# A change to a kernel

A Trainium2 kernel in Tile. Each change is traced through the code before it is run; then its result is given, and at the end why.

## The inputs

From the reference program:

~~~python
D_MODEL = 1024
BATCH = 1
SEQ = 256
DEPTH = 1
DA_HEADS = 8
DA_HEAD_DIM = 64
DA_V_DIM = 2 * DA_HEAD_DIM
DA_QK_W = DA_HEADS * 2 * DA_HEAD_DIM
DA_V_W = DA_HEADS * DA_V_DIM
Q_BLOCK = 128
DIL_PAIRS = ((128, 1), (512, 4), (2048, 16))
DIL_HEADS_PER_GROUP = 4
DIL_HEADS = DIL_HEADS_PER_GROUP * len(DIL_PAIRS)
DIL_HEAD_DIM = 64
DIL_W = DIL_HEADS * DIL_HEAD_DIM
DIL_OUT_W = DIL_HEADS_PER_GROUP * DIL_HEAD_DIM
N_BRANCH = 2
IN_COLS = 2 * DA_QK_W + DA_V_W + 3 * DIL_W + N_BRANCH * D_MODEL
ROPE_THETA = 500000.0
ROT_DIM = 16
D_FF = 2816
EPS = 1e-6
NEG = -1e30
N_META = 16
D_HY = 512
HY_GROUPS = 8
HY_SHORT = 3
HY_EMB = 33
HY_BANDS = (HY_EMB - 1) // 2
HY_FFN = 64
HY_TARGET = 1e-2
HY_DECAY_HI = 0.3
HY_DECAY_LO = 1.5
D_RG = 1024
RG_HEADS = 8
RG_HEAD_DIM = D_RG // RG_HEADS
RG_CONV = 4
RG_C = 8.0
PEER_HEADS = 8
N_KEYS = 128
N_EXPERTS = N_KEYS * N_KEYS
D_KEY = 256
D_HALF = D_KEY // 2
PEER_TOPK = 16
PEER_CHUNK = 16
D_IN = 3 * D_HY + 2 * D_RG + 2 * D_MODEL
def setup_inputs(seed=0):
    out = dict(first_inputs(seed))
    for name, value in second_inputs(seed + 1).items():
        if name != "x":
            out[name + "_2"] = value
    return out
def setup_inputs(seed=0):
    import zlib
    import numpy as np
    out = dict(_drawn_inputs(seed))
    spreads = {}
    factors = {'g_final_2': 8.287,
     'g_mix_2': 2.815,
     'b_gate_2': 7.675,
     'hy_conv_b_2': 2.895,
     'hy_b1_2': 2.889,
     'hy_freq_2': 8.0,
     'rg_gate_b_2': 27.47,
     'g_ffn_2': 30.728,
     'rg_conv_b_2': 6.03}
    for name, (base, spread) in spreads.items():
        noise = np.random.default_rng([zlib.crc32(name.encode()), seed]).standard_normal(out[name].shape)
        drawn = base * np.exp(spread * noise) if base else spread * noise
        out[name] = __import__('jax').numpy.asarray(drawn.astype(out[name].dtype))
    for name, factor in factors.items():
        out[name] = (out[name] * factor).astype(out[name].dtype)
    return out
~~~

## The kernel

This version passes the check below. Parts that the changes do not touch are left out, as marked.

~~~python
import math
from contextlib import ExitStack
from itertools import chain
import numpy as np
import concourse.bass as bass
from concourse import mybir
from concourse._compat import with_exitstack
F32 = mybir.dt.float32
F32R = mybir.dt.float32r
BF16 = mybir.dt.bfloat16
I32 = mybir.dt.int32
U32 = mybir.dt.uint32
AF = mybir.ActivationFunctionType
ALU = mybir.AluOpType
AX = mybir.AxisListType
PSUM = bass.MemoryType.PSUM
D = 1024
T = 256
META = 16
L = T + META
NFF = 22
EPS = 1e-6
NEG = -1e30
THETA = 500000.0
LAG = 6
HALVES = (slice(0, 512), slice(512, 1024))
FREE_ACC, FREE_MM = ("tr", "tr", "acc", "acc"), ("tr", "tr", "mm", "mm")
DA_SCALE = 0.125
LAM_INIT = 0.8 - 0.6 * math.exp(-0.3 * 0)
TC = ((0, 91), (91, 91), (182, 90))
NF = L + 1
FC = 91
RAW, NH, NL, AHEAD = 3, 4, 4, 4
MAGIC = 12582912.0
INV2PI = float(np.float32(1.0 / (2.0 * math.pi)))
TWO_PI = 2.0 * math.pi
PI_A = float(np.float32(6.28125))
PI_B = float(np.float32(TWO_PI - 6.28125))
PI_C = float(np.float32(TWO_PI - 6.28125 - float(np.float32(TWO_PI - 6.28125))))
PRE1, PREM, PRE2, MIX, FFN = range(5)
POST1, POSTM, POST2, FINAL = range(4)
def _col_blocks(w, nk, per):
    k, c = w.shape
    a = w.reshape(nk, 128, c // (128 * per), per, 128).transpose(2, 1, 3, 0, 4)
    return a.reshape(-1, 128, 1024)
def _row_blocks(w):
    return w.reshape(-1, 128, 1024)
def _ffn_stream(w_gu, w_down):
    gu = _col_blocks(w_gu, 8, 1)
    dn = _row_blocks(w_down)
    out = []
    for j in range(NFF):
        out += [gu[j], gu[NFF + j]]
        if j:
            out.append(dn[j - 1])
    out.append(dn[NFF - 1])
    return out
GATES_A = 2
MIX_ORDER = [(0, 0), (0, 1), (0, 2), (1, 0), (1, 1), (1, 2)]
# ... lines 60 to 94 left out
COLS = {}
def _columns(a):
    parts = []
    n = 0
    def put(name, x):
        nonlocal n
        COLS[name] = n
        n += x.shape[1]
        parts.append(x.astype(np.float32, copy=False))
    def chan(x):
        return np.ascontiguousarray(x.reshape(-1, 128).T)
    def pad(x):
        return np.concatenate([x, np.zeros((128 - x.shape[0], x.shape[1]), np.float32)], axis=0)
# ... lines 108 to 127 left out
def _constants():
# ... lines 129 to 142 left out
    for win, dil in ((128, 1), (512, 4), (2048, 16)):
        ok = ((q - k) % dil == 0) & (np.abs(q - k) <= win // 2)
        masks.append(np.where(ok, 0.0, NEG))
    mk = np.stack(masks).reshape(3, 2, 128, T).transpose(2, 0, 1, 3)
    c["masks"] = np.ascontiguousarray(mk).astype(ml_dtypes.bfloat16)
# ... lines 148 to 176 left out
def host_layout(a):
# ... lines 178 to 188 left out
    d["skip"] = a["hy_skip_2"]
    d["gate_w"] = np.ascontiguousarray(a["rg_gate_w_2"][0].reshape(32, 128, 128).transpose(1, 0, 2))
    d["keys"] = np.ascontiguousarray(a["peer_keys_2"][0].reshape(16, 128, 128).transpose(2, 0, 1))
    d.update(_constants())
    return d
class Stream:
    def __init__(self, nc, pool, srcs):
        self.nc, self.pool = nc, pool
        self.src = [s[i] for s in srcs for i in range(s.shape[0])]
        self.raw, self.out = {}, {}
        self.loaded = self.done = self.used = 0
        self.pool_every = 0
    def load_to(self, n):
        while self.loaded < min(n, len(self.src)):
            t = self.pool.tile([128, 1024], F32, tag="raw", name="raw", bufs=RAW)
            self.nc.sync.dma_start(t, self.src[self.loaded])
            self.raw[self.loaded] = t
            self.loaded += 1
    def split_to(self, n):
        nc = self.nc
        while self.done < min(n, len(self.src)):
# ... lines 210 to 212 left out
            h = self.pool.tile([128, 1024], F32R, tag="wh", name="wh", bufs=NH)
            lo = self.pool.tile([128, 1024], F32R, tag="wl", name="wl", bufs=NL)
            nc.scalar.copy(h, raw)
            eng = nc.gpsimd if self.pool_every and i % self.pool_every == 0 else nc.vector
            eng.tensor_tensor(lo, raw, h.bitcast(F32), op=ALU.subtract)
            self.out[i] = (h, lo)
            self.done += 1
            self.load_to(i + 1 + RAW)
    def next(self, ahead=AHEAD):
        i = self.used
        self.used += 1
        self.split_to(i + ahead)
        return self.out.pop(i)
class Pump:
    def __init__(self):
        self.active = []
    def add(self, gen):
        self.active.append(gen)
    def step(self):
        for g in list(self.active):
            try:
                next(g)
            except StopIteration:
                self.active.remove(g)
    def drain(self):
        while self.active:
            self.step()
@with_exitstack
def body(ctx, tc, a, o, upto=99):
    nc = tc.nc
    ctx.enter_context(tc.manual_schedule())
    P0 = ctx.enter_context(tc.tile_pool(name="p0", bufs=1))
    PS = ctx.enter_context(tc.tile_pool(name="ps", bufs=1, space=PSUM))
    ws = Stream(nc, P0, [a["ws"], a["us"], a["vs"]])
    pump = Pump()
    def psum(tag):
        return PS.tile([128, 512], F32, tag=tag, name=tag, bufs={"mm": 2, "acc": 3, "od": 1, "tr": 2}[tag])
    def accs():
        return [psum("acc"), psum("acc"), psum("acc"), psum("od")]
    def cols(name, i=0, n=1):
        k = COLS[name] + i
        return col_t[:, k:k + n]
    def mm3(out, lh, ll, rh, rl, start, stop):
        nc.tensor.matmul(out, lh, rh, start=start, stop=False)
        nc.tensor.matmul(out, lh, rl, start=False, stop=False)
        nc.tensor.matmul(out, ll, rh, start=False, stop=stop)
    def gemm_w(out, w, xs, nk=8, base=0):
        h, lo = w
        for n in range(nk):
            sl = slice((base + n) * 128, (base + n + 1) * 128)
            mm3(out, h[:, sl], lo[:, sl], xs[0][n], xs[1][n], n == 0, n == nk - 1)
    def gemm_rows(acc, w, xh, xl, start, stop):
        h, lo = w
        for tt in range(2):
            ts_ = slice(tt * 128, tt * 128 + 128)
            for hf in range(2):
                cs = slice(hf * 512, hf * 512 + 512)
                mm3(acc[2 * tt + hf], xh[:, ts_], xl[:, ts_], h[:, cs], lo[:, cs], start, stop)
    def split(h, lo, src, eng=None):
        nc.scalar.copy(h, src)
        (eng or nc.vector).tensor_tensor(lo, src, h.bitcast(F32), op=ALU.subtract)
    xctx = ctx.enter_context(ExitStack())
    PX = xctx.enter_context(tc.tile_pool(name="px", bufs=1))
    ident = P0.tile([128, 128], F32, name="ident")
    col_t = P0.tile([128, a["cols"].shape[1]], F32, name="col_t")
    nhalf = P0.tile([128, 16], F32, name="nhalf")
    hT = P0.tile([128, 8, L], F32R, tag="hT", name="hT")
    lT = P0.tile([128, 8, L], F32R, tag="lT", name="lT")
    x = PX.tile([128, 2, D], F32, name="x")
# ... lines 282 to 287 left out
    def gain(i, pool):
        g = pool.tile([128, D], F32, tag="gain", name="gain", bufs=1)
        nc.gpsimd.dma_start(g, a["gains"][i:i + 1, :].to_broadcast([128, D]))
        return g
    xs_all = ([hT[:, k, :] for k in range(8)], [lT[:, k, :] for k in range(8)])
    xs_x = ([hT[:, k, META:L] for k in range(8)], [lT[:, k, META:L] for k in range(8)])
    def inv_root(r, s, eps):
        p, n = r.shape
        nc.gpsimd.tensor_scalar(r, s, eps, None, op0=ALU.add)
        nc.gpsimd.tensor_tensor(r, r, nhalf[:p, :n], op=ALU.pow)
    def row_sum(pool, src, p=128):
        sq = pool.tile([128, D], F32, tag="junk", name="junk", bufs=1)
        r = pool.tile([128, 1], F32, tag="rstd", name="rstd", bufs=4)
        nc.scalar.activation(sq[:p], src, AF.Square, scale=1.0 / 32.0, accum_out=r[:p])
        return r[:p]
    def finish(acc, ops):
        for n, i in ((0, 0), (0, 1), (0, 2), (1, 0), (1, 1), (0, 3), (1, 2), (1, 3)):
            (h, lo), xh, xl = ops[n]
            ts_, cs = slice(i // 2 * 128, i // 2 * 128 + 128), slice(i % 2 * 512, i % 2 * 512 + 512)
            mm3(acc[i], xh[:, ts_], xl[:, ts_], h[:, cs], lo[:, cs], False, n == 1)
    def half_sums(pool, src, factor=1.0, junk=None):
        sq = pool.tile([128, D], F32, tag="junk", name="junk", bufs=1) if junk is None else junk
        ss = pool.tile([128, 2], F32, tag="ssq2", name="ssq2", bufs=2)
        for hf, sl in enumerate(HALVES):
            nc.scalar.activation(sq[:, sl], src(sl), AF.Square, scale=1.0 / (32.0 * factor), accum_out=ss[:, hf:hf + 1])
        return ss
    def rstd(pool, ss, factor=1.0):
        r = pool.tile([128, 1], F32, tag="rstd", name="rstd", bufs=4)
        nc.gpsimd.tensor_scalar(r, ss[:, 0:1], ss[:, 1:2], EPS / (factor * factor), op0=ALU.add, op1=ALU.add)
        nc.gpsimd.tensor_tensor(r, r, nhalf[:, :1], op=ALU.pow)
        return r
    def residual(pool, acc, g, factor):
# ... lines 320 to 325 left out
        for tt in range(2):
            ss.append(half_sums(pool, lambda sl: acc[2 * tt + sl.start // 512], factor))
            ys.append(pool.tile([128, D], F32, tag="xn", name="xn", bufs=2))
        for tt in range(2):
# ... lines 330 to 334 left out
    def norm_x(pool, gi, tags, early=lambda: None):
        ss = [half_sums(pool, lambda sl: x[:, tt, sl]) for tt in range(2)]
        pts = [psum(t) for t in tags]
        for tt in range(2):
            r = rstd(pool, ss[tt])
            y = pool.tile([128, D], F32, tag="xn", name="xn", bufs=2)
# ... lines 341 to 349 left out
    def evac_norm(src, k, gi, c0, n):
        h, lo = hT[:, k, c0:c0 + n], lT[:, k, c0:c0 + n]
        g = cols("g_pre", gi * 8 + k)
        nc.scalar.activation(h, src, AF.Copy, scale=g)
        nc.vector.scalar_tensor_tensor(lo, src, g, h.bitcast(F32), op0=ALU.mult, op1=ALU.subtract)
    def norm_meta(pool, gi):
        meta = pool.tile([META, D], F32, name="meta")
# ... lines 357 to 371 left out
    def ffn(pool, gpost, gi, tags):
        acc = accs()
        hs = {}
        def down(j):
            ah, al = hs.pop(j)
            gemm_rows(acc, ws.next(), ah, al, j == 0, j == NFF - 1)
        for j in range(NFF):
# ... lines 379 to 381 left out
            s = pool.tile([128, T], F32, tag="silu", name="silu", bufs=2)
            nc.scalar.activation(s, pt[:, :T], AF.Silu)
            av = pool.tile([128, T], F32, tag="av", name="av", bufs=2)
            nc.vector.tensor_tensor(av, s, pt[:, T:], op=ALU.mult)
            ah = pool.tile([128, T], F32R, tag="ah", name="ah", bufs=3)
            al = pool.tile([128, T], F32R, tag="al", name="al", bufs=3)
# ... lines 388 to 396 left out
    def dump():
        for tt in range(2):
            nc.sync.dma_start(o[tt * 128:(tt + 1) * 128, :], x[:, tt, :])
    def range_reduce(pool, out, arg, shift, shape):
        k = pool.tile(shape, F32, tag="rr_k", name="rr_k", bufs=1)
        nc.vector.tensor_scalar(k, arg, INV2PI, shift / TWO_PI, op0=ALU.mult, op1=ALU.add)
        nc.vector.tensor_scalar(k, k, MAGIC, None, op0=ALU.add)
        nc.vector.tensor_scalar(k, k, -MAGIC, None, op0=ALU.add)
        nc.vector.scalar_tensor_tensor(out, k, -PI_A, arg, op0=ALU.mult, op1=ALU.add)
        nc.vector.scalar_tensor_tensor(out, k, -PI_B, out, op0=ALU.mult, op1=ALU.add)
        nc.vector.scalar_tensor_tensor(out, k, -PI_C, out, op0=ALU.mult, op1=ALU.add)
        if shift:
            nc.vector.tensor_scalar(out, out, shift, None, op0=ALU.add)
        nc.vector.tensor_scalar(out, out, 3.1415925, -3.1415925, op0=ALU.min, op1=ALU.max)
    mctx = ctx.enter_context(ExitStack())
    MC = mctx.enter_context(tc.tile_pool(name="mc", bufs=1))
    swapm = MC.tile([128, 128], F32, name="swapm")
    identb = MC.tile([128, 128], BF16, name="identb")
    masks = MC.tile([128, 3, 2, T], BF16, name="masks")
    posi = MC.tile([128, T], I32, name="posi")
    ropeC = MC.tile([128, T], F32, name="ropeC")
    ropeS = MC.tile([128, T], F32, name="ropeS")
    ones = MC.tile([64, 128], F32, name="ones")
    lprod = MC.tile([64, 2], F32, name="lprod")
    lexp = MC.tile([128, 2], F32, name="lexp")
    nlam = MC.tile([128, 1], F32, name="nlam")
    def mixer_tables(FP):
# ... lines 424 to 427 left out
        ang = FP.tile([128, T], F32, name="ang")
# ... lines 429 to 448 left out
    def first_splits():
        ws.pool_every = 2
        ws.split_to(2)
        ws.pool_every = 0
    with tc.tile_pool(name="ffn1", bufs=1) as FP:
# ... lines 454 to 458 left out
    with tc.tile_pool(name="mix", bufs=1) as MP:
        va = MP.tile([128, 2, D], F32, tag="va", name="va")
        ov = MP.tile([128, 2, 8, 128], F32, name="ov")
        oaH = MP.tile([128, 8, T], F32R, name="oaH")
        oaL = MP.tile([128, 8, T], F32R, name="oaL")
        vz = MP.tile([128, 2, 12, 128], F32, name="vz")
        kdiag = [MP.tile([128, 2, T], F32, name=f"kdiag{i}") for i in range(3)]
# ... lines 466 to 469 left out
        acc = accs()
        for k in range(8):
            gemm_rows(acc, ws.next(), hT[:, k, META:L], lT[:, k, META:L], k == 0, k == 7)
        for tt in range(2):
            for hf in range(2):
                sl = slice(hf * 512, hf * 512 + 512)
                if hf:
                    nc.scalar.copy(va[:, tt, sl], acc[2 * tt + hf])
                else:
                    nc.vector.tensor_copy(va[:, tt, sl], acc[2 * tt + hf])
        def qk_block(tag):
            pt = psum("mm")
            gemm_w(pt[:, :T], ws.next(), xs_x)
            t = MP.tile([128, T], F32, tag=tag, name=tag, bufs=2)
            nc.scalar.copy(t, pt[:, :T])
            return t
        def rope_pair(qs, ks, res):
# ... lines 487 to 493 left out
            m2 = MP.tile([128, 2, T], F32, tag="m2", name="m2", bufs=1)
            nc.vector.tensor_tensor(m2, sw.rearrange("p (a t) -> p a t", a=2),
                                    ropeS[:, None, :].to_broadcast([128, 2, T]), op=ALU.mult)
            qr = MP.tile([128, T], F32, tag="qr", name="qr", bufs=2)
# ... lines 498 to 500 left out
            for c in range(2):
                ps_ = slice(c * 64, c * 64 + 64)
                nc.vector.tensor_tensor(kd[ps_, c, :], ks[ps_], m2[ps_, 1], op=ALU.add)
            res.append((qr, kd))
            yield
        def scores(qr, kd, mask):
            out = []
            for qt in range(2):
                sc = psum("acc")
                if mask is not None:
                    nc.tensor.matmul(sc, identb, masks[:, mask, qt][:, None, :].to_broadcast([128, 2, T]),
                                     start=True, stop=False)
                nc.tensor.matmul(sc, qr[:, qt * 128:qt * 128 + 128], kd.rearrange("p a t -> p (a t)"),
                                 start=mask is None, stop=True)
                out.append(sc.rearrange("p (a t) -> p a t", a=2))
            return out
        def exps(sc, e, mx, nb, ls):
            for qt in range(2):
                nc.vector.tensor_reduce(mx[:, qt, :], sc[qt], axis=AX.X, op=ALU.max)
                nc.vector.tensor_scalar(nb[:, qt, :], mx[:, qt, :], -DA_SCALE, None, op0=ALU.mult)
                for c in range(2):
                    nc.scalar.activation(e[:, qt, c, :], sc[qt][:, c, :], AF.Exp, bias=nb[:, qt, c:c + 1],
                                         scale=DA_SCALE, accum_out=ls[:, qt, c:c + 1])
        def transpose4(src):
            pt = psum("tr")
            v = pt.rearrange("p (k q) -> p k q", k=2)
            for qt in range(2):
                for kc in range(2):
                    nc.tensor.transpose(v[:, kc, qt * 128:qt * 128 + 128],
                                        src[:, qt, kc * 128:kc * 128 + 128], ident)
            return v
        def diff_head(h, qs, ks):
# ... lines 533 to 537 left out
            e = MP.tile([128, 2, 2, T], F32, tag="e", name="e", bufs=2)
            mx = MP.tile([128, 2, 2], F32, tag="mx", name="mx", bufs=2)
            nb = MP.tile([128, 2, 2], F32, tag="nb", name="nb", bufs=2)
            ls = MP.tile([128, 2, 2], F32, tag="ls", name="ls", bufs=2)
# ... lines 542 to 552 left out
            aT = MP.tile([128, 2, T], F32, tag="aT", name="aT", bufs=2)
# ... lines 554 to 561 left out
            nc.vector.tensor_copy(ov[:, :, h, :], pv[:, :T].rearrange("p (q e) -> p q e", q=2))
            heads_done.append(h)
        heads_done = []
        lock = []
        def subln():
            while len(heads_done) < 8:
                yield
            sq = MP.tile([128, 2, 8, 128], F32, tag="big", name="sq", bufs=1)
            ss = MP.tile([128, 2, 8], F32, name="ss")
# ... lines 571 to 580 left out
            for c in range(4):
                sl = (slice(None), c // 2, slice(4 * (c % 2), 4 * (c % 2) + 4))
                nc.gpsimd.tensor_tensor(ov[sl], ov[sl], ss[sl][:, :, None].to_broadcast([128, 4, 128]), op=ALU.mult)
                yield
            while lock[:1] != [0]:
                yield
            for i in range(4):
# ... lines 588 to 606 left out
        odH = MP.tile([128, 2, T], F32R, name="odH")
        odL = MP.tile([128, 2, T], F32R, name="odL")
        dl = {}
        def dil_scores(s, g, qs, ks):
# ... lines 611 to 616 left out
            if g == 0:
                dl[s] = (MP.tile([128, 3, 2, 2, T], F32, tag="big2", name="ed", bufs=1),
                         MP.tile([128, 3, 2, 2], F32, tag="mxd", name="mxd", bufs=2),
                         MP.tile([128, 3, 2, 2], F32, tag="nbd", name="nbd", bufs=2),
                         MP.tile([128, 3, 2, 2], F32, tag="lsd", name="lsd", bufs=2))
# ... lines 622 to 626 left out
            m = MP.tile([128, 2, 2], F32, tag="md", name="md", bufs=2)
# ... lines 628 to 636 left out
            for gg in range(3):
                for c in range(2):
                    for qt in range(2):
                        eng = nc.vector if qt else nc.gpsimd
                        eng.tensor_scalar(e[:, gg, qt, c, :], e[:, gg, qt, c, :], mx[:, gg, qt, c:c + 1],
                                          None, op0=ALU.mult)
                yield
            yield
            while s and lock[:1] != [2]:
                yield
            od = psum("od")
            vs, es = {}, {}
            for n in range(8):
                if 1 <= n <= 6:
                    es[n - 1] = MP.tile([128, 2, T], F32, tag="eT", name="eT", bufs=2)
# ... lines 652 to 664 left out
        def gate_blocks(c0, c1):
            if not sg:
                sg.extend(MP.tile([128, 8, T], F32, tag=t, name=f"sg_{t}") for t in ("va", "big"))
            for c in range(c0, c1):
                for i in range(2):
                    pt = psum("mm")
                    gemm_w(pt[:, :T], ws.next(), xs_x)
                    if i:
                        nc.scalar.copy(sg[i][:, c, :], pt[:, :T])
                    else:
                        nc.vector.tensor_copy(sg[i][:, c, :], pt[:, :T])
                    pump.step()
# ... lines 677 to 699 left out
                        nc.scalar.copy(dst[:, :, :, c, c * 64:c * 64 + 64], pv[:, :, :, c, :])
                gate_blocks(0, GATES_A)
        gate_blocks(GATES_A, 8)
        nc.scalar.activation(sg[0], sg[0], AF.Sigmoid)
        nc.scalar.activation(sg[1], sg[1], AF.Sigmoid)
        oxs = ([oaH[:, k, :] for k in range(8)], [oaL[:, k, :] for k in range(8)])
        dxs = ([odH[:, k, :] for k in range(2)], [odL[:, k, :] for k in range(2)])
        ws.pool_every = 2
        for c in range(8):
            pt = psum("mm")
            gemm_w(pt[:, :T], ws.next(), oxs)
            nc.vector.tensor_tensor(sg[0][:, c, :], pt[:, :T], sg[0][:, c, :], op=ALU.mult)
            pump.step()
        pump.drain()
        ws.pool_every = 0
        merged = []
        def merge_out():
            c, m = merged.pop(0)
            split(hT[:, c:c + 2, META:L], lT[:, c:c + 2, META:L], m)
        for b in range(4):
            if b % 2 == 0:
                w = ws.next()
            pt = psum("acc")
            for j in range(2):
                gemm_w(pt[:, j * T:j * T + T], w, dxs, nk=2, base=2 * (2 * (b % 2) + j))
            c = 2 * b
            m = MP.tile([128, 2, T], F32, tag="xn", name="mg", bufs=2)
            nc.vector.tensor_tensor(m, pt.rearrange("p (a t) -> p a t", a=2), sg[1][:, c:c + 2, :], op=ALU.mult)
            nc.gpsimd.tensor_tensor(m, m, sg[0][:, c:c + 2, :], op=ALU.add)
            merged.append((c, m))
            if b:
                merge_out()
        merge_out()
        acc = accs()
        g = gain(POSTM, MP)
        for k in range(6):
            gemm_rows(acc, ws.next(), hT[:, k, META:L], lT[:, k, META:L], k == 0, False)
        finish(acc, [(ws.next(AHEAD - n), hT[:, k, META:L], lT[:, k, META:L]) for n, k in enumerate((6, 7))])
        residual(MP, acc, g, 1.0)
        norm_x(MP, PRE2, FREE_ACC)
    mctx.close()
    if upto == 2:
        return dump()
    hctx = ctx.enter_context(ExitStack())
    PH = hctx.enter_context(tc.tile_pool(name="ph", bufs=1))
    dft = PH.tile([91, 2, 3, NF], F32, name="dft")
    idft = PH.tile([91, 2, 3, T], F32, name="idft")
    spec = PH.tile([91, 2, 3, 512], F32, name="spec")
    nc.gpsimd.dma_start(dft, a["dft"])
    nc.gpsimd.dma_start(idft, a["idft"])
    cdec = PH.tile([128, 16], F32, name="cdec")
    ncd = PH.tile([128, 16], F32, name="ncd")
    def rg_decay():
        lam = cols("rg_lam", 0, 16)
        nc.vector.tensor_scalar(cdec, lam, -1.0, None, op0=ALU.mult)
        nc.vector.tensor_tensor(cdec, cdec, lam, op=ALU.min)
        nc.scalar.activation(cdec, cdec, AF.Exp)
        yield
        nc.vector.tensor_scalar(cdec, cdec, 1.0, None, op0=ALU.add)
        nc.scalar.activation(cdec, cdec, AF.Ln)
        yield
        nc.vector.tensor_scalar(ncd, lam, -1.0, 0.0, op0=ALU.mult, op1=ALU.max)
        nc.vector.tensor_tensor(cdec, cdec, ncd, op=ALU.add)
        nc.vector.tensor_scalar(ncd, cdec, -8.0, None, op0=ALU.mult)
        nc.vector.tensor_scalar(cdec, cdec, 8.0, None, op0=ALU.mult)
    def filt(HP):
        decay = HP.tile([91, 3, 512], F32, name="decay")
        zT = HP.tile([33, L], F32, name="zT")
        w1 = HP.tile([33, 64], F32, name="w1")
        w2 = HP.tile([64, 64], F32, name="w2")
        w3 = HP.tile([65, 1024], F32, name="w3")
        skip = HP.tile([1, 512], F32, name="skip")
        for t, n in ((decay, "decay"), (zT, "zT"), (w1, "hy_w1"), (w2, "hy_w2"), (w3, "hy_w3"), (skip, "skip")):
            nc.gpsimd.dma_start(t, a[n])
        hd = HP.tile([65, L], F32, name="hd")
        hr = HP.tile([64, L], F32, name="hr")
        nc.gpsimd.memset(hd, 1.0)
        yield
        for n, (w, src) in enumerate(((w1, zT), (w2, hd[:64]))):
            pt = psum("tr")
            nc.tensor.matmul(pt[:64, :L], w, src, start=True, stop=True)
            yield
            nc.vector.tensor_scalar(hr, pt[:64, :L], cols("mlp", 2 * n)[:64], cols("mlp", 2 * n + 1)[:64],
                                    op0=ALU.add, op1=ALU.mult)
            ha = HP.tile([64, L], F32, tag="ha", name="ha", bufs=1)
            range_reduce(HP, ha, hr, 0.0, [64, L])
            nc.scalar.activation(hd[:64], ha, AF.Sin)
            yield
        ks = HP.tile([91, 3, 512], F32, name="ks")
        kd = HP.tile([91, 3, 512], F32, name="kd")
        kf = HP.tile([91, 512], F32, name="kf")
        kb = HP.tile([91, 512], F32, name="kb")
        for i, (t0, n) in enumerate(TC):
            pts = []
            for j in range(2):
                pt = psum("tr")
                nc.tensor.matmul(pt[:n], hd[:, t0:t0 + n], w3[:, j * 512:j * 512 + 512], start=True, stop=True)
                pts.append(pt)
            yield
            nc.vector.tensor_tensor(kf[:n], pts[0][:n], decay[:n, i], op=ALU.mult)
            nc.vector.tensor_tensor(kb[:n], pts[1][:n], decay[:n, i], op=ALU.mult)
            if i == 0:
                nc.vector.tensor_copy(kb[0:1], skip)
            nc.gpsimd.tensor_tensor(ks[:n, i], kf[:n], kb[:n], op=ALU.add)
            nc.gpsimd.tensor_tensor(kd[:n, i], kb[:n], kf[:n], op=ALU.subtract)
            yield
        for part, src in ((0, ks), (1, kd)):
            for f in range(3):
                pt = psum("tr")
                for i, (t0, n) in enumerate(TC):
                    nc.tensor.matmul(pt[:FC], dft[:n, part, i, f * FC:(f + 1) * FC], src[:n, i],
                                     start=i == 0, stop=i == 2)
                yield
                nc.scalar.copy(spec[:, part, f], pt[:FC])
                yield
    with tc.tile_pool(name="ffn2", bufs=1) as FP:
        pump.add(chain(rg_decay(), norm_meta(FP, MIX), filt(FP)))
        ffn(FP, gain(POST2, FP), MIX, FREE_ACC)
    if upto == 3:
        return dump()
    with tc.tile_pool(name="b2", bufs=1) as BP:
        rxp = BP.tile([128, 8, L + 6], F32, tag="rxp", name="rxp")
        nc.gpsimd.memset(rxp, 0.0)
        xc = [BP.tile([128, 8, L], F32, name=f"xc{d}") for d in range(2)]
        rr = BP.tile([128, 8, L], F32, tag="rr", name="rr")
        ii = BP.tile([128, 8, L], F32, tag="ii", name="ii")
        aa = BP.tile([128, 8, L], F32, name="aa")
        got = {"rx": 0, "conv": 0, "hy": 0}
        def rg_taps(b, first):
            for d in range(2):
                out = xc[d][:, b, :]
                for j in ((0,) if first else (1, 2, 3)):
                    off = 3 - j if d == 0 else 3 + j
                    src = rxp[:, b, off:off + L]
                    w = cols("rg_w", (d * 4 + j) * 8 + b)
                    if first:
                        nc.gpsimd.tensor_scalar(out, src, w, cols("rg_b", d * 8 + b), op0=ALU.mult, op1=ALU.add)
                    else:
                        nc.vector.scalar_tensor_tensor(out, src, w, out, op0=ALU.mult, op1=ALU.add)
        def rg_conv():
            for b in range(9):
                while got["rx"] <= min(b, 7):
                    yield
                if b:
                    rg_taps(b - 1, False)
                    got["conv"] = b
                if b < 8:
                    rg_taps(b, True)
                yield
        def gate_load(d):
            gate_w = BP.tile([128, 16, 128], F32, tag="gate_w", name="gate_w")
            nc.scalar.dma_start(gate_w, a["gate_w"][:, d * 16:d * 16 + 16, :])
            return gate_w
        def rg_gates(d, gate_w, per):
            for b0 in range(0, 8, per):
                while got["conv"] < min(b0 + per + 1, 8):
                    yield
                pts = {}
                for b in range(b0, b0 + per):
                    for g in range(2):
                        pts[b, g] = psum("od" if b % 2 and g else "acc")
                        nc.tensor.matmul(pts[b, g][:, :L], gate_w[:, g * 8 + b, :], xc[d][:, b, :],
                                         start=True, stop=True)
                yield
                for b in range(b0, b0 + per):
                    for g, dst in ((0, rr), (1, ii)):
                        nc.scalar.activation(dst[:, b, :], pts[b, g][:, :L], AF.Sigmoid,
                                             bias=cols("gate_b", (d * 2 + g) * 8 + b))
        def rg_scan(d):
            first = 0 if d == 0 else L - 1
            for b in range(8):
                nc.scalar.activation(aa[:, b, :], rr[:, b, :], AF.Exp, scale=ncd[:, d * 8 + b:d * 8 + b + 1])
                nc.scalar.activation(rr[:, b, :], rr[:, b, :], AF.Tanh, scale=cdec[:, d * 8 + b:d * 8 + b + 1])
                nc.gpsimd.tensor_tensor(xc[d][:, b, :], xc[d][:, b, :], ii[:, b, :], op=ALU.mult)
                nc.gpsimd.tensor_tensor(ii[:, b, :], aa[:, b, :], aa[:, b, :], op=ALU.mult)
                if b % 2:
                    yield
                    for c in (b - 1, b):
                        nc.vector.scalar_tensor_tensor(rr[:, c, :], ii[:, c, :], 1.0, rr[:, c, :], op0=ALU.add,
                                                       op1=ALU.mult)
            nc.scalar.activation(rr, rr, AF.Sqrt)
            nc.gpsimd.memset(rr[:, :, first:first + 1], 1.0)
            yield
            for b in range(8):
                nc.vector.tensor_tensor(rr[:, b, :], rr[:, b, :], xc[d][:, b, :], op=ALU.mult)
                if d == 0:
                    nc.vector.tensor_tensor_scan(xc[d][:, b, :], aa[:, b, :], rr[:, b, :], 0.0,
                                                 op0=ALU.mult, op1=ALU.add)
                else:
                    nc.vector.tensor_tensor_scan(xc[d][:, b, ::-1], aa[:, b, ::-1], rr[:, b, ::-1], 0.0,
                                                 op0=ALU.mult, op1=ALU.add)
                    nc.gpsimd.tensor_tensor(xc[0][:, b, META:], xc[0][:, b, META:], xc[1][:, b, META:],
                                            op=ALU.add)
                if b % 2:
                    yield
        def rg_chain():
            gw = gate_load(0)
            yield from rg_gates(0, gw, 1)
            gw = gate_load(1)
            yield from rg_scan(0)
            yield from rg_gates(1, gw, 2)
            yield from rg_scan(1)
        def rg_end(rgg, yrH, yrL):
            nc.scalar.activation(rgg, rgg, AF.Gelu_apprx_tanh)
            for b in range(8):
                nc.vector.tensor_tensor(rgg[:, b, :], rgg[:, b, :], xc[0][:, b, META:], op=ALU.mult)
                split(yrH[:, b, :], yrL[:, b, :], rgg[:, b, :])
        ws.pool_every = 2
        pump.add(rg_conv())
        pump.add(rg_chain())
        for b in range(8):
            pt = psum("mm")
            gemm_w(pt[:, :L], ws.next(), xs_all)
            nc.scalar.copy(rxp[:, b, 3:3 + L], pt[:, :L])
            pump.step()
            got["rx"] = b + 1
        hyp = BP.tile([128, L + 2], F32, name="hyp0"), BP.tile([128, L + 2], F32, name="hyp1")
        for t in hyp:
            nc.gpsimd.memset(t, 0.0)
        hu = BP.tile([128, 12, L], F32, tag="hu", name="hu")
        vt = BP.tile([91, 3, 512], F32, name="vt")
        for n in range(12):
            blk = 4 + n if n < 8 else n - 8
            pt = psum("mm")
            gemm_w(pt[:, :L], ws.next(), xs_all)
            t = hyp[n % 2]
            nc.scalar.copy(t[:, 1:1 + L], pt[:, :L])
            out = hu[:, n, :]
            for j in range(3):
                w = cols("hy_w", j * 12 + blk)
                if j == 0:
                    nc.vector.tensor_scalar(out, t[:, 0:L], w, cols("hy_b", blk), op0=ALU.mult, op1=ALU.add)
                else:
                    nc.vector.scalar_tensor_tensor(out, t[:, j:j + L], w, out, op0=ALU.mult, op1=ALU.add)
            if 4 <= n < 8:
                nc.gpsimd.tensor_tensor(out, out, hu[:, n - 4, :], op=ALU.mult)
            pump.step()
        hyH = BP.tile([128, 4, T], F32R, tag="meta", name="hyH")
        hyL = BP.tile([128, 4, T], F32R, tag="gain", name="hyL")
        def hyena():
            for i, (t0, n) in enumerate(TC):
                pt = psum("tr")
                for c in range(4):
                    nc.tensor.transpose(pt[:n, c * 128:c * 128 + 128], hu[:, 4 + c, t0:t0 + n], ident)
                yield
                nc.scalar.copy(vt[:n, i], pt[:n])
            yield
            for f in range(3):
                pts = []
                for part in range(2):
                    pt = psum("tr")
                    for i, (t0, n) in enumerate(TC):
                        nc.tensor.matmul(pt[:FC], dft[:n, part, i, f * FC:(f + 1) * FC], vt[:n, i],
                                         start=i == 0, stop=i == 2)
                    pts.append(pt)
                yield
                us = BP.tile([91, 2, 512], F32, tag="junk", name="us", bufs=1)
                tmp = BP.tile([91, 2, 512], F32, tag="xn", name="tmp", bufs=2)
                nc.scalar.copy(us[:, 0], pts[0][:FC])
                nc.scalar.copy(us[:, 1], pts[1][:FC])
                kc, kd = spec[:, 0, f], spec[:, 1, f]
                nc.gpsimd.tensor_tensor(tmp[:, 0], us[:, 1], kd, op=ALU.mult)
                nc.vector.tensor_tensor(tmp[:, 1], us[:, 1], kc, op=ALU.mult)
                nc.vector.tensor_tensor(kc, us[:, 0], kc, op=ALU.mult)
                nc.gpsimd.tensor_tensor(kd, us[:, 0], kd, op=ALU.mult)
                nc.vector.tensor_tensor(kc, kc, tmp[:, 0], op=ALU.add)
                nc.vector.tensor_tensor(kd, kd, tmp[:, 1], op=ALU.subtract)
                yield
            for c in range(4):
                pt = psum("tr")
                for n in range(6):
                    part, f = divmod(n, 3)
                    nc.tensor.matmul(pt[:, :T], spec[:, part, f, c * 128:c * 128 + 128], idft[:, part, f],
                                     start=n == 0, stop=n == 5)
                yield
                nc.vector.tensor_tensor(hu[:, c, :T], pt[:, :T], hu[:, 8 + c, META:], op=ALU.mult)
                split(hyH[:, c, :], hyL[:, c, :], hu[:, c, :T])
                got["hy"] = c + 1
                yield
        pump.add(hyena())
        rgg = BP.tile([128, 8, T], F32, tag="rxp", name="rgg")
        for b in range(8):
            pt = psum("mm")
            gemm_w(pt[:, :T], ws.next(), xs_x)
            nc.scalar.copy(rgg[:, b, :], pt[:, :T])
            pump.step()
        glg = [BP.tile([128, 8, T], F32, tag=t, name=f"glg_{t}") for t in ("gate_w", "glg")]
        for b in range(16):
            pt = psum("mm")
            gemm_w(pt[:, :T], ws.next(), xs_x)
            nc.scalar.copy(glg[b // 8][:, b % 8, :], pt[:, :T])
            pump.step()
        while got["hy"] < 4:
            pump.step()
        for b in range(8):
            nc.scalar.activation(glg[0][:, b, :], glg[0][:, b, :], AF.Sigmoid, bias=cols("b_gate", b))
        hxs = ([hyH[:, k, :] for k in range(4)], [hyL[:, k, :] for k in range(4)])
        th = BP.tile([128, 8, T], F32, tag="hu", name="th")
        for i in range(4):
            pt = psum("mm")
            w = ws.next()
            for j in range(2):
                gemm_w(pt[:, j * T:j * T + T], w, hxs, nk=4, base=4 * j)
            nc.vector.tensor_tensor(th[:, 2 * i:2 * i + 2, :], pt.rearrange("p (a t) -> p a t", a=2),
                                    glg[0][:, 2 * i:2 * i + 2, :], op=ALU.mult)
            pump.step()
            pump.step()
        pump.drain()
        yrH = BP.tile([128, 8, T], F32R, tag="rr", name="yrH")
        yrL = BP.tile([128, 8, T], F32R, tag="ii", name="yrL")
        rg_end(rgg, yrH, yrL)
        for b in range(8):
            nc.scalar.activation(glg[1][:, b, :], glg[1][:, b, :], AF.Sigmoid, bias=cols("b_gate", 8 + b))
        rxs = ([yrH[:, k, :] for k in range(8)], [yrL[:, k, :] for k in range(8)])
        for c in range(8):
            pt = psum("mm")
            gemm_w(pt[:, :T], ws.next(), rxs)
            m = BP.tile([128, T], F32, tag="mg", name="mg", bufs=2)
            nc.vector.tensor_tensor(m, pt[:, :T], glg[1][:, c, :], op=ALU.mult)
            nc.gpsimd.tensor_tensor(m, m, th[:, c, :], op=ALU.add)
            split(hT[:, c, META:L], lT[:, c, META:L], m)
        ws.pool_every = 0
        acc = accs()
        for k in range(6):
            gemm_rows(acc, ws.next(), hT[:, k, META:L], lT[:, k, META:L], k == 0, False)
        finish(acc, [(ws.next(AHEAD - n), hT[:, k, META:L], lT[:, k, META:L]) for n, k in enumerate((6, 7))])
        residual(BP, acc, None, 1.0)
        norm_x(BP, FFN, FREE_ACC)
    hctx.close()
    if upto == 4:
        return dump()
    res = nc.dram_tensor("res", (T, D), F32, kind="Internal").ap()
    for tt in range(2):
        nc.sync.dma_start(res[tt * 128:(tt + 1) * 128, :], x[:, tt, :])
    xctx.close()
    PP = ctx.enter_context(tc.tile_pool(name="peer", bufs=1))
    DP = ctx.enter_context(tc.tile_pool(name="dp", bufs=1, space=bass.MemoryType.DRAM))
    iota = PP.tile([128, 128], F32, name="iota")
    nc.gpsimd.dma_start(iota, a["iota"])
    eT = [PP.tile([128, 3, 128], F32, name=f"eT{tt}") for tt in range(2)]
    stored = [DP.tile([128, 8 if i < 15 else 4, T], F32, name=f"act{i}") for i in range(16)]
    def experts_in(i, between=pump.step):
        pt = psum("mm")
        gemm_w(pt[:, :T], ws.next(), xs_x)
        between()
        gemm_w(pt[:, T:], ws.next(), xs_x)
        st = PP.tile([128, 2, T], F32, tag="st", name="st", bufs=2)
        last[i] = st
        nc.scalar.activation(st, pt.rearrange("p (e t) -> p e t", e=2), AF.Gelu_apprx_tanh)
        if i < 62:
            nc.scalar.dma_start(stored[i // 4][:, 2 * (i % 4):2 * (i % 4) + 2, :], st)
    last = {}
    n_in = [0]
    with tc.tile_pool(name="route", bufs=1) as RP:
        keys = RP.tile([128, 16, 128], F32, name="keys")
        nc.gpsimd.dma_start(keys, a["keys"])
        v = RP.tile([128, 2, 16, 16], F32, name="v")
        vi = RP.tile([128, 2, 16, 16], U32, name="vi")
        def top16(val, idx, src, n):
            scr = RP.tile([128, 256], F32, tag="scr", name="scr", bufs=1)
            nc.vector.max(val[:, 0:8], src)
            nc.vector.max_index(idx[:, 0:8], val[:, 0:8], src)
            nc.vector.match_replace(scr[:, :n], val[:, 0:8], src, -3.0e38)
            nc.vector.max(val[:, 8:16], scr[:, :n])
            nc.vector.max_index(idx[:, 8:16], val[:, 8:16], scr[:, :n])
        def key_scores(b, qb):
            pt = psum("acc")
            for tt in range(2):
                nc.tensor.matmul(pt[:, tt * 128:tt * 128 + 128], qb[:, tt * 128:tt * 128 + 128], keys[:, b, :],
                                 start=True, stop=True)
            yield
            for tt in range(2):
                top16(v[:, tt, b], vi[:, tt, b], pt[:, tt * 128:tt * 128 + 128], 128)
        ws.pool_every = 2
        for b in range(16):
            pt = psum("mm")
            gemm_w(pt[:, :T], ws.next(), xs_x)
            qb = RP.tile([128, T], F32, tag="qb", name="qb", bufs=2)
            nc.scalar.copy(qb, pt[:, :T])
            pump.step()
            pump.add(key_scores(b, qb))
        def route(tt):
            B4 = [128, 8, 16, 16]
            vf = RP.tile([128, 16, 16], F32, tag="vf", name="vf", bufs=1)
            nc.vector.tensor_copy(vf, vi[:, tt])
            cand = RP.tile([128, 8, 256], F32, tag="cand", name="cand")
            vv = v[:, tt].rearrange("p (h two) k -> p h two k", two=2)
            fv = vf.rearrange("p (h two) k -> p h two k", two=2)
            nc.gpsimd.tensor_tensor(cand.rearrange("p h (i j) -> p h i j", i=16),
                                    vv[:, :, 0, :, None].to_broadcast(B4),
                                    vv[:, :, 1, None, :].to_broadcast(B4), op=ALU.add)
            cs = RP.tile([128, 8, 16], F32, tag="cs", name="cs", bufs=1)
            ci = RP.tile([128, 8, 16], U32, tag="ci", name="ci", bufs=1)
            yield
            yield
            for h in range(8):
                top16(cs[:, h], ci[:, h], cand[:, h], 256)
                yield
            ee = RP.tile([128, 3, 8, 16], F32, tag="ee", name="ee", bufs=1)
            ex = RP.tile([128, 8, 16], F32, tag="ex", name="ex", bufs=1)
            nc.vector.tensor_tensor(ex, cs, cs[:, :, 0:1].to_broadcast([128, 8, 16]), op=ALU.subtract)
            nc.scalar.activation(ex, ex, AF.Exp)
            pos = RP.tile([128, 2, 8, 16], F32, tag="pos", name="pos", bufs=1)
            cf = RP.tile([128, 8, 16], F32, tag="cf", name="cf", bufs=1)
            nc.vector.tensor_copy(cf, ci)
            nc.vector.tensor_scalar(pos[:, 0], cf, 1.0 / 16.0, -7.5 / 16.0, op0=ALU.mult, op1=ALU.add)
            nc.vector.tensor_scalar(pos[:, 0], pos[:, 0], MAGIC, None, op0=ALU.add)
            nc.vector.tensor_scalar(pos[:, 0], pos[:, 0], -MAGIC, None, op0=ALU.add)
            nc.vector.scalar_tensor_tensor(pos[:, 1], pos[:, 0], -16.0, cf, op0=ALU.mult, op1=ALU.add)
            sm = RP.tile([128, 8], F32, tag="sm", name="sm", bufs=1)
            nc.vector.tensor_reduce(sm, ex, axis=AX.X, op=ALU.add)
            nc.vector.reciprocal(sm, sm)
            nc.vector.tensor_tensor(ee[:, 2], ex, sm[:, :, None].to_broadcast([128, 8, 16]), op=ALU.mult)
            yield
            for p in range(2):
                oh = RP.tile([128, 8, 16, 16], F32, tag="oh", name="oh")
                nc.vector.tensor_tensor(oh, pos[:, p, :, :, None].to_broadcast(B4),
                                        iota[:, None, None, :16].to_broadcast(B4), op=ALU.is_equal)
                yield
                nc.gpsimd.tensor_tensor(oh, oh, fv[:, :, p, None, :].to_broadcast(B4), op=ALU.mult)
                yield
                yield
                nc.vector.tensor_reduce(ee[:, p], oh, axis=AX.X, op=ALU.add)
                yield
            pt = psum("tr")
            for n in range(3):
                nc.tensor.transpose(pt[:, n * 128:n * 128 + 128], ee[:, n].rearrange("p h k -> p (h k)"), ident)
            yield
            nc.scalar.copy(eT[tt], pt[:, :384].rearrange("p (n t) -> p n t", n=3))
        def route_all():
            yield
            for tt in range(2):
                yield from route(tt)
        pump.add(route_all())
        while pump.active:
            experts_in(n_in[0])
            n_in[0] += 1
            pump.step()
        ws.pool_every = 0
    with tc.tile_pool(name="dense", bufs=1) as GP:
        gd = GP.tile([128, 128, T], F32, name="gd")
        iotab = GP.tile([128, 128], BF16, name="iotab")
        nc.gpsimd.tensor_copy(iotab, iota)
        wp = GP.tile([128, 2, 128], F32, name="wp")
        def weight_parts(w):
            b = GP.tile([128, 128], BF16, tag="ow", name="wb", bufs=8)
            for src, rest in ((w, wp[:, 0]), (wp[:, 0], wp[:, 1])):
                nc.vector.tensor_copy(b, src)
                nc.vector.tensor_tensor(rest, src, b, op=ALU.subtract)
                nc.vector.tensor_copy(src, b)
        def weights_dense():
            ohs = {}
            for t in range(T + LAG):
                if t < T:
# ... lines 1154 to 1156 left out
                    oh = GP.tile([128, 4, 128], BF16, tag="ow", name="oh2", bufs=8)
# ... lines 1158 to 1179 left out
        def paced(i):
            for _ in range(min(i + 1, busy) * total // busy - min(i, busy) * total // busy):
                pump.step()
        sv = {}
        def fetch(b):
            if b < 16:
                sv[b] = P0.tile([128, 8, T], F32, tag="lT" if b % 2 else "hT", name="sv")
                nc.gpsimd.dma_start(sv[b][:, :8 if b < 15 else 4, :], stored[b])
        order = list(range(124, 128)) + list(range(124))
        def act_split(n):
            e = order[n]
            src = last[e // 2] if e >= 124 else sv[e // 8][:, e % 8 - e % 2:e % 8 - e % 2 + 2, :]
            if e % 2 == 0:
                nc.gpsimd.tensor_tensor(src, src, gd[:, e:e + 2, :], op=ALU.mult)
            ah = GP.tile([128, T], F32R, tag="ow", name="ah", bufs=8)
            al = GP.tile([128, T], F32R, tag="ow", name="al", bufs=8)
            split(ah, al, src[:, e % 2])
            if e % 8 == 7 and e < 120:
                fetch(e // 8 + 2)
            return ah, al
# ... lines 1200 to 1208 left out
        acc = accs()
        for n in range(126):
            nxt.append(act_split(n + 2))
            ah, al = nxt.pop(0)
            gemm_rows(acc, ws.next(), ah, al, n == 0, False)
        gf = P0.tile([128, D], F32, tag="raw", name="gf", bufs=RAW)
        nc.scalar.dma_start(gf, a["gains"][FINAL:FINAL + 1, :].to_broadcast([128, D]))
        x2 = [P0.tile([128, D], F32, tag="raw", name="x2", bufs=RAW) for tt in range(2)]
# ... lines 1217 to 1222 left out
        jk = P0.tile([128, D], F32, tag="wh", name="jk", bufs=NH)
        ss = [half_sums(GP, lambda sl: x2[tt][:, sl], junk=jk) for tt in range(2)]
        for tt in range(2):
            r = rstd(GP, ss[tt])
            for hf, sl in enumerate(HALVES):
                nc.vector.scalar_tensor_tensor(x2[tt][:, sl], x2[tt][:, sl], r, gf[:, sl], op0=ALU.mult, op1=ALU.mult)
                eng = nc.scalar if hf else nc.sync
                eng.dma_start(o[tt * 128:(tt + 1) * 128, sl], x2[tt][:, sl])
def kernel(**inputs):
# ... lines 1232 to 1237 left out
    for name, v in data.items():
        arrays[f"in_{name}_dram"] = v
        args[name] = nc.dram_tensor(f"in_{name}_dram", v.shape, mybir.dt.from_np(v.dtype), kind="ExternalInput").ap()
    out = nc.dram_tensor("out_0_dram", (T, D), F32, kind="ExternalOutput").ap()
# ... lines 1242 to 1246 left out
~~~

## The check

Each version is built for the chip and then run in the instruction-level simulator with its race detector on. The run must end, and the outputs must be finite and agree with the reference within bounds. A version can fail by a data race, a semaphore race, a deadlock, NaN or inf, wrong values, a read of memory that it has not written, or a refusal by the build. The simulator fills memory that was never written with NaN and refuses most reads of bytes that still belong to an earlier tile. Tile gives a tile its slot at its first write; tiles of one tag take their slots in the order in which the code first writes them, while other ready work may be reordered; a deadlock over slots is found when the kernel is built.

## Change 1, to the kernel above

~~~diff
--- before.py
+++ after.py
@@ -852,7 +852,7 @@
             return gate_w
         def rg_gates(d, gate_w, per):
             for b0 in range(0, 8, per):
-                while got["conv"] < min(b0 + per + 1, 8):
+                while got["conv"] < min(b0 + per + 2, 8):
                     yield
                 pts = {}
                 for b in range(b0, b0 + per):
@@ -871,12 +871,9 @@
                 nc.scalar.activation(aa[:, b, :], rr[:, b, :], AF.Exp, scale=ncd[:, d * 8 + b:d * 8 + b + 1])
                 nc.scalar.activation(rr[:, b, :], rr[:, b, :], AF.Tanh, scale=cdec[:, d * 8 + b:d * 8 + b + 1])
                 nc.gpsimd.tensor_tensor(xc[d][:, b, :], xc[d][:, b, :], ii[:, b, :], op=ALU.mult)
-                nc.gpsimd.tensor_tensor(ii[:, b, :], aa[:, b, :], aa[:, b, :], op=ALU.mult)
-                if b % 2:
-                    yield
-                    for c in (b - 1, b):
-                        nc.vector.scalar_tensor_tensor(rr[:, c, :], ii[:, c, :], 1.0, rr[:, c, :], op0=ALU.add,
-                                                       op1=ALU.mult)
+                yield
+                nc.vector.tensor_tensor(ii[:, b, :], aa[:, b, :], aa[:, b, :], op=ALU.mult)
+                nc.vector.scalar_tensor_tensor(rr[:, b, :], ii[:, b, :], 1.0, rr[:, b, :], op0=ALU.add, op1=ALU.mult)
             nc.scalar.activation(rr, rr, AF.Sqrt)
             nc.gpsimd.memset(rr[:, :, first:first + 1], 1.0)
             yield
~~~

### Trace

1. The diff, hunk by hunk.
 - Hunk 1: in `rg_gates` the wait becomes `got["conv"] < min(b0 + per + 2, 8)`. It shifts when gate matmuls are traced. They read `gate_w` and `xc[d]` and write PSUM tags `acc` and `od`.
 - Hunk 2: in `rg_scan` the square of `aa` moves from GpSimd to Vector, and the update of `rr` is done per `b`. There is one `yield` for each `b` instead of one per pair. Buffers are `aa`, `rr`, `ii`, `xc[d]`; no new tile or tag.

2. Can the new threshold never be met? `rg_conv` sets `got["conv"] = b` for b = 1..8, and `min(..., 8)` caps the demand at 8. The wait always ends.

3. Operands of the moved square: `ii[:, b, :]`, `aa[:, b, :]`, each [128, 272] F32 in SBUF. Both inputs start at partition 0, so the different-quadrant hang named in the Trainium skill's VectorE page does not apply. The old `ii` is read by the GpSimd product into `xc[d]`, traced before the square overwrites it; Tile orders that pair. `rr[b]` holds tanh when it is updated, and all eight updates precede `Sqrt`. The arithmetic is unchanged.

4. Step timing is what really changes, so pump steps are numbered. The rx loop gives s0..s7, the hyena-projection loop s8..s19, the `rgg` loop s20..s27, and the `glg` loop starts with s28. In the rx loop `pump.step()` precedes `got["rx"] = b + 1`, so step s_k sees rx = k.
 - `rg_conv`: s0 yields; s1 does b = 0; s2 gives conv = 1; s_k gives conv = k-1; s9 gives conv = 8.
 - `rg_chain` was added after it, so it sees that value in the same step.

5. Before the change, gates d=0: b0 = 0 needs 2, met at s3; b0 = 7 at s10. The scan starts at s11, its pair yields fall at s11..s14, Sqrt at s15, the second loop at s16..s19. `rg_gates(1, gw, 2)` puts b0 = 0, 2, 4, 6 at s20, s21, s22, s23. The last `gate_w` read is at s23.

6. After the change, gates d=0: b0 = 0 needs 3, met at s4; b0 = 5 needs 8, met at s9; b0 = 7 at s11. At s12 come its sigmoids, `gate_load(1)` and scan b = 0. Scan yields for b = 0..7 fall at s12..s19; Sqrt and memset at s20; second loop at s21..s24. Gates d=1 then place b0 = 0, 2, 4, 6 at s25, s26, s27, s28.

7. Does any tile want these slots by then? `rgg` takes tag `rxp` at s20, but `rxp` was last read at s9; that closes. `yrH` and `yrL` take `rr` and `ii` after `pump.drain()`; that closes. But `glg[0]` has tag `gate_w`, in pool `b2` with `bufs=1`. Its first write, `nc.scalar.copy(glg[b // 8][:, b % 8, :], pt[:, :T])` with b = 0, is traced before s28. The second `gate_w` tile is still to be read at s28 by the matmuls for b = 6 and 7.

8. Can that copy go ahead anyway? The single slot is free only after those matmuls. At s28 they are traced behind the sigmoids of b0 = 4: `acc` has three slots, and b0 = 4 used three `acc` plus `od`. So the b0 = 6 matmuls need slots freed by sigmoids on ScalarE, traced after the copy on that same engine. The Trainium skill's PSUM page states that the ScalarE queue is strict FIFO.
 With the code's order kept (`tc.manual_schedule()`), copy waits for matmul, matmul waits for sigmoid, sigmoid waits behind copy: a cycle. With the code as it stands, only hoisting the sigmoids ahead of the blocked copy would break it.

9. Remaining place: `glg[1]` has its own tag. `hyena` shares `tr`, which `rg_chain` does not touch. After `drain` no scan work is left. Nothing else moves past a boundary.

10. Weighing: values and operands stay sound, and the threshold itself costs one step. The per-`b` yields cost four more, pushing the last `gate_w` read from s23 to s28, one step beyond the first write of its successor. The expected failure is a slot deadlock at build; the remaining doubt is whether ready sigmoids may be scheduled before the blocked copy.

Verdict before the run: it deadlocks (chance of passing: 14 in 100).

### Result

The version deadlocked.

~~~text
DeadlockException: Deadlock detected!
Tile acc_8715 (needed by I-8716, InstMatmult from kernel.py::861) is waiting for a slot of tag 'acc' (without tag= or offset=, a tile's tag is its name) of pool 'ps' (bufs=3); all of that tag's slots are held by acc_8659, acc_8661, acc_8663.
Tile glg_gate_w_8677 (needed by I-8710, InstTensorCopy from kernel.py::987) is waiting for a slot of tag 'gate_w' of pool 'b2' (bufs=1); all of that tag's slots are held by gate_w_8024.
Tile raw_8736 (needed by I-8737, InstDMACopy from kernel.py::204) is waiting for a slot of tag 'raw' (without tag= or offset=, a tile's tag is its name) of pool 'p0' (bufs=3); all of that tag's slots are held by raw_8576, raw_8628, raw_8684.
If the tiles on a line above must be live at the same time, raise bufs= for their tag or give some of them another tag.
  line 1239, in kernel: with _tile.TileContext(nc) as tc:
~~~

## Trying a fix

Steps 7 and 8 found this: glg_gate_w_8677 (I-8710) waits for gate_w_8024, whose last reads, b0 = 6, wait as acc_8715 (I-8716) for acc_8659, acc_8661 and acc_8663. The per-b yield set it off; the last gate_w read must be traced before the first glg[0] copy.

~~~diff
--- before.py
+++ after.py
@@ -872,5 +872,6 @@
                 nc.scalar.activation(rr[:, b, :], rr[:, b, :], AF.Tanh, scale=cdec[:, d * 8 + b:d * 8 + b + 1])
                 nc.gpsimd.tensor_tensor(xc[d][:, b, :], xc[d][:, b, :], ii[:, b, :], op=ALU.mult)
-                yield
+                if b % 2:
+                    yield
                 nc.vector.tensor_tensor(ii[:, b, :], aa[:, b, :], aa[:, b, :], op=ALU.mult)
                 nc.vector.scalar_tensor_tensor(rr[:, b, :], ii[:, b, :], 1.0, rr[:, b, :], op0=ALU.add, op1=ALU.mult)
~~~

Yielding only at odd b puts the first scan's pauses at s12 to s15, Sqrt at s16, the second loop at s17 to s20 and the gates of d = 1 at s21 to s24. The copy into glg[0] comes after s27, leaving three steps spare. The square stays on Vector, the update stays per b and the new threshold stays. Even b now runs without a pause, but Tile orders its operands; no tile or space is added, so little risk remains. Chance of passing: 93 in 100.

The patched version passed the check.

The run confirms that pausing only at odd `b` removes the slot cycle; the patched version was not run on a chip. It cures the fault, but gives up all four pauses that change 1 added to each scan's first loop, which again has four. The last `gate_w` read need not be traced before the copy, as the try has it; it must not wait for work that ScalarE holds behind the copy. "The per-b yield set it off" is incomplete: with the old threshold the last `gate_w` read falls at s27, still before the copy. Restoring `b0 + per + 1` is thus another place to mend, which no run tested.

## Why change 1 failed

The rule: a tile takes its slot at its first write, which under `tc.manual_schedule()` must not be placed ahead of work, on the same in-order engine, that the freeing of that slot waits for. This follows from the code and the message; the Trainium skill's PSUM page gives the strict FIFO. Before the change nothing but step timing protected the slot: the last `gate_w` read, at s23, was traced well ahead of the copy.

On a chip. The build stops while the instructions are being ordered, so no program exists and nothing reaches a chip.

The trace in hindsight. The verdict was right. Step 8 decided it, built on the counts of steps 4 to 7. Recounted, they hold: `conv` is k-1 at step k, the last `gate_w` read is at s23 before and s28 after, and `b0 = 4` takes three `acc` slots and one `od`. The result settles step 10's doubt "whether ready sigmoids may be scheduled before the blocked copy": they were not. Step 8 relied on `manual_schedule()` keeping the code's order, which was an assumption until the message. The stalled `raw` tile was not foreseen, but it is likely only a consequence, since `nc.scalar.copy(h, raw)` also sits on ScalarE. The patched version moves that last read to s24 and shows no second fault.

To carry over. When a change adds yields to a generator pumped beside a main loop, or makes it wait longer, recount, for each tag whose slots the two share, the step of its last use of a tile against the step where the main loop first writes the tile that takes that slot, and check which engine's queue that write would block.
